# A change to a kernel

A Trainium2 kernel in raw Bass. Each change is traced through the code before it is run; then its result is given, and at the end why.

## The inputs

From the reference program:

~~~python
D_MODEL = 1024
BATCH = 1
SEQ = 256
DEPTH = 2
GRID_W = 64
CTX_LEN = 256
D_MIX = 1024
HEAD_DIM = 64
EPS = 1e-6
A_GROUPS = 4
A_WIDTH = A_GROUPS * HEAD_DIM
CHUNK = 128
B_HEADS = 8
B_KV_HEADS = 2
B_GROUP = B_HEADS // B_KV_HEADS
B_WIDTH = B_HEADS * HEAD_DIM
B_KV_WIDTH = B_KV_HEADS * HEAD_DIM
Q_BLOCK = 128
ATTN_SCALE = HEAD_DIM ** -0.5
ROPE_THETA = 10000.0
HALF_ROT = HEAD_DIM // 2
ROPE_FREQS = HALF_ROT // 2
C_HEADS = 4
C_WIDTH = C_HEADS * HEAD_DIM
M_CHUNK = 128
F_BIAS_LO = 3.0
F_BIAS_HI = 6.0
SPLIT_SIZES = (A_WIDTH, A_WIDTH, A_WIDTH,
               B_WIDTH, B_KV_WIDTH, B_KV_WIDTH, B_WIDTH,
               C_WIDTH, C_WIDTH, C_WIDTH, C_WIDTH, C_WIDTH, 4 * C_HEADS)
D_IN = 3 * A_WIDTH + 2 * B_WIDTH + 2 * B_KV_WIDTH + 5 * C_WIDTH + 4 * C_HEADS
N_MIXERS = 4
N_HEADS = D_MODEL // HEAD_DIM
RMS_EPS = 1e-6
NEG_INF = -1e30
ATTN_QBLOCK = 128
MOBA_BLOCK = 256
MOBA_TOPK = 3
MOBA_QCHUNK = 32
MLA_HEADS = N_HEADS
MLA_Q_LORA = 3 * D_MODEL // 8
def setup_inputs(seed=0):
    out = dict(first_inputs(seed))
    for name, value in second_inputs(seed + 1).items():
        if name != "x":
            out[name + "_2"] = value
    return out
def setup_inputs(seed=0):
    import zlib
    import numpy as np
    out = dict(_drawn_inputs(seed))
    spreads = {}
    factors = {'b_ada': 4.994,
     'g_norm': 6.622,
     'b_s': 8.0,
     'g_q': 8.0,
     'g_k': 8.0,
     'g_head': 8.0,
     'norm_mix_2': 5.507,
     'norm_final_2': 2.846,
     'b_q_norm_2': 8.0,
     'b_kv_norm_2': 8.0,
     'ffn_conv_b_2': 3.706}
    for name, (base, spread) in spreads.items():
        noise = np.random.default_rng([zlib.crc32(name.encode()), seed]).standard_normal(out[name].shape)
        drawn = base * np.exp(spread * noise) if base else spread * noise
        out[name] = jnp.asarray(drawn.astype(out[name].dtype))
    for name, factor in factors.items():
        out[name] = (out[name] * factor).astype(out[name].dtype)
    return out
~~~

## The kernel

This version passes the check below. Parts that the changes do not touch are left out, as marked.

~~~python
from contextlib import ExitStack
import numpy as np
import concourse.bass as bass
from concourse import mybir
F32 = mybir.dt.float32
F32R = mybir.dt.float32r
ALU = mybir.AluOpType
ACT = mybir.ActivationFunctionType
AXX = mybir.AxisListType.X
P = 128
D = 1024
KD = D // P
# ... lines 13 to 31 left out
    at = 0
# ... lines 33 to 41 left out
    at = 0
# ... lines 43 to 59 left out
    put("low", np.where(j <= i, 0, NEG))
    put("up", np.where(j >= i, 0, NEG))
    put("low01", j <= i)
    row = np.arange(P)
    gate_row, max_row = row % 64 < 16, (row % 64 >= 32) & (row % 64 < 48)
    used = (gate_row | max_row)[:, None]
    put("chunk_of", used & (row[:, None] % 16 // 4 == np.arange(4)))
    put("head_of", used & (row[:, None] % 4 == np.array(HEAD_ORDER)))
    put("row_gate", gate_row[:, None])
    put("row_one", max_row[:, None])
    put("row_sign", (gate_row.astype(np.float32) - max_row)[:, None])
    put("up01", j >= i)
    def rot(half):
        first = (j % (2 * half)) < half
        return np.where(first & (i == j + half), -1.0, 0.0) + np.where(~first & (i == j - half), 1.0, 0.0)
    put("rot16", rot(16))
    t = np.arange(SEQ)
    f16 = (np.float32(THETA) ** (-np.arange(16, dtype=np.float32) / 16)).astype(np.float32)
    d = np.arange(P) % 64
    pos = np.where(d[:, None] < 32, t[None] // GRID_W, t[None] % GRID_W).astype(np.float32)
    ang = pos * f16[d % 16][:, None]
    put("cos1", np.cos(ang))
    put("sin1", np.sin(ang))
    inv = (np.float32(THETA) ** (-np.arange(0, 64, 2, dtype=np.float32) / 64)).astype(np.float32)
    ang = t[None].astype(np.float32) * inv[np.arange(P) % 32][:, None]
    put("cos2", np.cos(ang))
    put("sin2", np.where(d[:, None] < 32, -1.0, 1.0) * np.sin(ang))
    inv = (np.float32(THETA) ** (-np.arange(0, 32, 2, dtype=np.float32) / 32)).astype(np.float32)
    ang = t[None].astype(np.float32) * inv[np.arange(P) % 16][:, None]
    put("cosm", np.cos(ang))
    put("sinm", np.sin(ang))
    return c
ADA, IN, OUT, QKV, WO_A, LAT, UQ, UKV, WO_B, FFN_ORDER = 12, 13, 4, 12, 4, 3, 3, 2, 4, 33
def ffn_order():
    order = [("gate", 0), ("up", 0)]
    for c in range(NF):
        if c + 1 < NF:
            order += [("gate", c + 1), ("up", c + 1)]
        order.append(("down", c))
    return order
IN_BLOCK = {"au": 0, "av": 1, "az": 2, "bq0": 3, "bq1": 4, "bkv": 5, "bz0": 6, "bz1": 7, "cq": 8, "ck": 9, "cv": 10,
            "co": 11, "cz": 12}
IN_NAMES = ("head0", "head1", "ck", "bq0", "bq1", "cq", "au", "av", "az", "bz0", "bz1", "cz", "co")
HEAD_ORDER = (0, 2, 1, 3)
N_CHUNKS = 2 * (ADA + IN + OUT) + QKV + WO_A + LAT + UQ + UKV + WO_B + 2 * FFN_ORDER
UQ_JOBS = ((("r0", "n0"), ("n1", "r1"), ("n2",)), (("n3", "r2"), ("n4", "n5"), ("r3",)), (("n6", "n7"),))
# ... lines 106 to 112 stand in the diff
        self.sems, self.value, self.reached, self.raiser = {}, {}, {}, {}
        self.seen, self.alias = {}, {}
    def sem(self, kind):
        if kind not in self.sems:
            self.sems[kind] = self.ctx.enter_context(self.nc.semaphore(kind))
            self.value[kind] = 0
        return self.sems[kind]
    def raises(self, key, by=1):
        sem = self.sem(key[0])
        self.value[key[0]] += by
        assert key not in self.reached, key
        self.reached[key] = self.value[key[0]]
        return sem, by
    def when(self, key):
        return self.sem(key[0]), 1 if self.known is None else self.known[key]
    def due(self, eng, *keys):
        points = []
        for key in keys:
            while not isinstance(key, list) and key in self.alias:
                key = self.alias[key]
            if isinstance(key, list):
                points += self.due(eng, *key)
            elif key is not None:
                sem, value = self.when(key)
                who = (str(eng.engine), key[0])
                if self.seen.get(who, 0) < value:
                    self.seen[who] = value
                    points.append((sem, value))
        return points
class Use:
    def __init__(self, mem, name, n, fill, free, before):
        self.mem, self.empty = mem, before
        kind = name.rstrip("0123456789")
        self.full = (f"{kind}_filled_by_{fill}", name, n)
        self.read = {who: (f"{kind}_read_by_{who}", name, n) for who in free}
        self.freed = list(self.read.values())
class Buffer:
    def __init__(self, name, mem):
        self.name, self.mem, self.n, self.before = name, mem, 0, []
    def take(self, fill, free):
        u = Use(self.mem, self.name, self.n, fill, free, self.before)
        self.n += 1
        self.before = u.freed
        return u
class Ring:
    def __init__(self, name, mems):
        self.buffers, self.n = [Buffer(f"{name}{i}", m) for i, m in enumerate(mems)], 0
# ... lines 160 to 170 left out
def program(nc, known, stream, first, con, gate_b, b_s, w_s, last_gain, out):
    with ExitStack() as ctx:
# ... lines 173 to 235 left out
        twin = [ctx.enter_context(nc.psum_tensor(f"bank{2 * i}", [P, 2, 512], F32)) for i in range(4)]
        banks = Ring("bank", [twin[i // 2][:, i % 2] for i in range(8)]).buffers
        def ring_of(buffers):
            r = Ring("", [])
            r.buffers = buffers
            return r
        GBANK = ring_of(banks[0:4])
        ABANK = ring_of(banks[4:8])
        BESIDE = ring_of(banks[2:8])
        PBANK, ORBANK = ring_of(banks[0:2]), ring_of(banks[6:8])
        SPARE = Ring("spare", [PROJ[:, 6144 + 512 * i:6656 + 512 * i] for i in range(4)])
        PAIR_SCORES = ([ring_of(banks[2:3]), ring_of(banks[3:4])], [ring_of(banks[2::-2]), ring_of(banks[3::-2])])
        PAIR_TURNED = [ring_of(banks[4:5]), ring_of(banks[5:6])]
        OPAIR = ring_of(banks[6:8])
        tile = Ring("tile", TILE)
        small, large = ring_of(tile.buffers[0:5]), ring_of(tile.buffers[5:8])
# ... lines 252 to 283 left out
        def split_hi(act, upto):
            while done["hi"] < min(2 * upto, 2 * len(split_list)):
                c, h = split_list[done["hi"] // 2], done["hi"] % 2
                for point in due(act, c.loaded):
                    act.wait_ge(*point)
                if c.s >= SPLIT:
                    for point in due(act, split_list[c.s - SPLIT].used):
                        act.wait_ge(*point)
                part = slice(h * c.n // 2, (h + 1) * c.n // 2)
                nc.scalar.activation(c.w[0][:, part], c.raw[:, part], ACT.Copy).then_inc(*raises(c.hi[h]))
                done["hi"] += 1
        def split_lo(dve, upto):
            while done["lo"] < min(2 * upto, 2 * len(split_list)):
# ... lines 297 to 323 left out
        def stage(name):
            stages.append(Stage(name))
            return stages[-1]
        LN_EXP = "natural_log_exp_and_others"
        class AdaPair:
# ... lines 329 to 332 left out
            def take(self, ring, copied_by="dve"):
                self.row, self.turned = ring.take("pe", (copied_by,)), ring.take("pe", ("dve",))
# ... lines 335 to 348 left out
            def turn(self, e):
                for point in due(e, self.row.freed, self.turned.empty, ("x0_loaded", 0)):
                    e.wait_ge(*point)
                for j, src in enumerate((2, 3, 0, 1) if self.i < 4 else range(4)):
# ... lines 353 to 384 left out
        class AdaBeside:
            def __init__(self, pairs, ring, after):
                self.pairs, self.ring, self.steps = pairs, ring, 2 * len(pairs) + 1
                self.after = after
            def take_step(self, n):
                if n % 2 == 0 and n // 2 < len(self.pairs):
                    self.pairs[n // 2].take(self.ring)
# ... lines 392 to 398 left out
            def step(self, e, who, n):
# ... lines 400 to 404 left out
                split = split_hi if who == "act" else split_lo
                if n == self.steps - 2:
                    split(e, self.after.s + 0.5)
        def start(pairs):
            s = stage("start")
            sq = [tile.take("act", ("pe",) if k % 2 else ("dve",)) for k in range(KD)]
            spare_banks = ring_of(banks[4:7])
# ... lines 412 to 414 left out
            others = ring_of([b for b in tile.buffers if b.mem is not ri.mem])
# ... lines 416 to 424 left out
            def pe(e):
# ... lines 426 to 438 left out
                for j in (*by_token, keys):
                    first.fill_part(e, j, (0,))
                pairs[1].multiply(e, 1)
                for j in by_token[0:2]:
                    first.fill_part(e, j, (1,))
                pairs[1].turn(e)
                for j in (*by_token[2:], keys):
                    first.fill_part(e, j, (1,))
                pairs[2].multiply(e, 0)
                pairs[2].multiply(e, 1)
                for j in by_token[0:3]:
                    first.fill_part(e, j, (2,))
                pairs[2].turn(e)
                for j in (by_token[3], keys):
                    first.fill_part(e, j, (2,))
                for j in (*by_token, keys):
                    first.fill_part(e, j, (3,))
                pairs[3].multiply(e, 0)
                pairs[3].multiply(e, 1)
                for j in by_token[0:2]:
                    first.fill_part(e, j, (4,))
                pairs[3].turn(e)
                for j in (*by_token[2:], keys):
                    first.fill_part(e, j, (4,))
                for k in range(5, KD):
                    for j in (*by_token, keys):
                        first.fill_part(e, j, (k,))
# ... lines 466 to 492 left out
            def act(e):
# ... lines 494 to 510 left out
                split_hi(e, 0.5)
                act_operand(e, 0)
                split_hi(e, 1)
                pairs[1].copy_rows(e, "act")
                act_operand(e, 1)
                split_hi(e, 1.5)
                pairs[2].copy_rows(e, "act")
                split_hi(e, 2)
# ... lines 519 to 521 left out
                split_hi(e, 3)
# ... lines 523 to 562 left out
        def norm(name, src, nk, n, width, ready, gain, shift=None, dst=0, op_free=None, in_place=False,
# ... lines 564 to 570 left out
            spare = banks[0].take("pe", ("pe",))
            ri = tile.take("act", ("dve",))
            others = ring_of([b for b in tile.buffers if b.mem is not ri.mem])
            tmp = [] if in_place else [others.take("dve", ("act", "dve")) for _ in range(nk)]
            parts = [(v, slice(256 * v, 256 * (v + 1))) for v in range(nv)]
            def act_sum(e):
# ... lines 577 to 580 left out
                if not in_place and name != "norm0":
                    split_hi(e, ahead)
# ... lines 583 to 589 left out
            def act_operand(e):
                split_hi(e, ahead)
# ... lines 592 to 661 left out
        class SquareSum:
# ... lines 663 to 672 left out
            def add(self, e, ks):
                for k in ks:
# ... lines 675 to 728 left out
        def scaled_operand(name, src, nk, gain, ready, op_free, lo, dst=0, summed=None, gain_ready=None, given_by=None):
            s = Piece()
            s.ahead = len(split_list) + 2
            def act(e, ks=range(nk)):
                for point in due(e, op_free, gain_ready):
                    e.wait_ge(*point)
                for k in ks:
# ... lines 736 to 741 left out
            def dve(e, ks=range(nk)):
                for point in due(e, op_free, gain_ready):
                    e.wait_ge(*point)
                for k in ks:
# ... lines 746 to 751 left out
            if given_by is not None:
                given_by.gives = s
                s.act, s.dve = (lambda e, ks=(nk - 2, nk - 1), f=f: f(e, ks) for f in (act, dve))
# ... lines 755 to 784 left out
        class Job:
            def __init__(self, parts, who, evict, turn=None):
                self.parts, self.who, self.evict, self.turn = parts, who, evict, turn
                self.after_first = None
                self.ring = self.op_block = None
                self.head, self.frees_head = None, False
        def product(name, jobs, op_block, bank=None):
            s = stage(name)
            s.limit = None
            for j in jobs:
                j.u = (j.ring or bank or GBANK).take("pe", (j.who,))
# ... lines 796 to 805 left out
            def fill_bank(e, j):
                for point in due(e, j.u.empty):
                    e.wait_ge(*point)
                for n, (c, o, nk, pair) in enumerate(j.parts):
                    for point in due(e, c.lo):
                        e.wait_ge(*point)
                    for k in range(nk):
                        for point in due(e, (j.op_block or op_block)(k)):
                            e.wait_ge(*point)
                        w, x = pair(k)
                        mm = products(o(j.u.mem), w, x, k == 0, k == nk - 1)
                    if n == 0 and j.after_first is not None:
                        j.after_first(e)
                if j.turn is not None:
                    t, rows, width = j.turn
                    for point in due(e, t.full, ("x0_loaded", 0)):
                        e.wait_ge(*point)
                    for b in range(TT):
                        mm = nc.tensor.transpose(j.u.mem[:, width * b:width * (b + 1)],
                                                 t.mem[rows, P * b:P * (b + 1)], ident[rows, rows])
                mm.then_inc(*raises(j.u.full))
            def fill_part(e, j, ks):
                for k in ks:
                    for n, (c, o, nk, pair) in enumerate(j.parts):
                        weights = c.lo[k // 4] if j.head is None else j.head[k // 4].lo[k % 4 // 2]
                        for point in due(e, j.u.empty, weights, op_block(k)):
                            e.wait_ge(*point)
                        w, x = pair(k)
                        mm = products(o(j.u.mem), w, x, k == 0 and n == 0, k == nk - 1, skip=len(j.parts) > 1)
                if j.frees_head and ks[-1] == 3:
                    mm.then_inc(*raises(j.head[0].used))
                if ks[-1] == nk - 1:
                    mm.then_inc(*raises(j.u.full))
            def empty_bank(e, who, j, ahead=True):
                if j.who == who:
                    for point in due(e, j.u.full):
                        e.wait_ge(*point)
                    j.evict(e, j.u)
                if ahead:
                    split_next(e, who, j)
            def split_next(e, who, j):
                if j.frees_head:
                    split_ahead(e, who, j.head[1].s + 1 + SPLIT)
                for c, *_ in j.parts:
                    if c is not None and c.used == j.u.full:
                        split_ahead(e, who, c.s + 1 + SPLIT)
            def split_ahead(e, who, upto):
                if s.limit is not None:
# ... lines 854 to 860 stand in the diff
                for i, j in list(enumerate(jobs))[s.begun:]:
                    empty_bank(e, "act", j)
                    if s.gives is not None and i:
                        s.gives.act(e, range(2 * i - 2 if i > s.begun else 0, 2 * i))
            def dve(e):
                split_ahead(e, "dve", first.s + SPLIT)
                for i, j in list(enumerate(jobs))[s.begun:]:
                    empty_bank(e, "dve", j)
                    if s.gives is not None and i:
# ... lines 870 to 876 stand in the diff
            s.done = [k for j in jobs for k in j.u.freed]
            s.block = lambda k: jobs[k * len(jobs) // KD].u.freed
            return s
        def cols(c, k, lo, n, width=256):
            return tuple(w[:, k * width + lo:k * width + lo + n] for w in c.w)
        def op(k, lo, n):
            return (OPH[:, k, lo:lo + n], OPL[:, k, lo:lo + n])
        def fm_jobs(c, n, who, evict, first_token=0, order=range(KD)):
            def part(t, at):
                return (c, lambda m: m[:, at:at + n], KD,
                        lambda k: (cols(c, order[k], t * P, P), op(order[k], first_token, n)))
            if n == T:
                return [Job([part(t, 0)], who, lambda e, u, t=t: evict(e, u, t, u.mem[:])) for t in range(2)]
            return [Job([part(0, 0), part(1, n)], who,
                        lambda e, u: evict(e, u, None, u.mem[:].rearrange("p (t n) -> p t n", n=n)))]
        def tm_parts(c, lo, n, tts, at=0, first_token=0):
            return [(c, lambda m, i=i: m[:, at + i * n:at + (i + 1) * n], KD,
                     lambda k, tt=tt: (op(k, first_token + tt * P, P), cols(c, k, lo, n))) for i, tt in enumerate(tts)]
        def fill(who, e, t, ins_out, ins_in, u):
            for point in due(e, t.empty):
                e.wait_ge(*point)
            copy_out(who, ins_out, ins_in).then_inc(*raises(t.full))
        def copy_out(who, ins_out, ins_in, func=ACT.Copy, scale=1.0):
            if who == "act":
                return nc.scalar.activation(ins_out, ins_in, func, scale=scale)
            return nc.vector.tensor_copy(ins_out, ins_in)
        def projections(l, op_block, chunks_in):
            n = T if l == 0 else SEQ
            cs = dict(zip(IN_NAMES, chunks_in))
            s = Piece()
            def to(at, who, func=ACT.Copy, tokens=n):
                def evict(e, u, t, view):
                    dst = proj(at, 2)[:, :, 0:tokens] if t is None else proj(at + t)[:, 0, :]
                    copy_out(who, dst, view, func).then_inc(*raises(u.read[who]))
                return evict
            halves = [cs["head0"], cs["head1"]]
            for c in halves:
                c.n = WIDE
            def head(k, lo, n):
                at = k % 4 * HEAD + lo
                return tuple(w[:, at:at + n] for w in halves[k // 4].w)
            keys = Job([(None, lambda m: m[:], KD, lambda k: (head(k, 0, P), op(k, 0, T)))], "dve",
                       lambda e, u: nc.vector.tensor_copy(proj(KB)[:, 0, :], u.mem[:]).then_inc(*raises(u.read["dve"])))
            def evict_tokens(e, u, tt):
                for point in due(e, ("va_ones_set",)):
                    e.wait_ge(*point)
# ... lines 923 to 930 left out
            q = [j for i in range(2) for j in fm_jobs(cs[f"bq{i}"], n, "dve", to(QB + 2 * i, "dve"))]
            ck = fm_jobs(cs["ck"], T, "act", to(CK, "act", tokens=T))
            cq = fm_jobs(cs["cq"], n, "act", to(CQ, "act"))
            au = fm_jobs(cs["au"], n, "act", to(AU, "act", ACT.Gelu_apprx_tanh))
# ... lines 935 to 938 left out
            az = fm_jobs(cs["az"], n, "act", to(AZ, "act", ACT.Silu))
            bz = [j for i in range(2) for j in fm_jobs(cs[f"bz{i}"], n, "act", to(BZ + 2 * i, "act", ACT.Silu))]
            cz = fm_jobs(cs["cz"], n, "act", to(CZ, "act", ACT.Silu))
            co = fm_jobs(cs["co"], n, "act", to(CO, "act", ACT.Sigmoid))
            first_jobs = cv + [keys]
            for j, bank in zip(first_jobs, (*banks[0:4], banks[7])):
                j.ring = ring_of([bank])
            p = product(f"proj{l}", first_jobs + ck + q + cq + au + av + az + bz + cz + co, op_block, PBANK)
            p.pe = p.act = p.dve = None
            s.product, s.used = p, p.used
            s.jobs = {"keys": keys}
            for name, jobs in (("q", q), ("ck", ck), ("cv", cv), ("cq", cq), ("au", au), ("av", av), ("az", az),
                               ("bz", bz), ("cz", cz), ("co", co)):
                s.jobs.update({f"{name}_{i}": j for i, j in enumerate(jobs)})
# ... lines 953 to 976 left out
            def filled_together(names):
                jobs, st = [s.jobs[name] for name in names], stage(f"proj{l}_together")
                ahead = jobs[0].head[1].s + 2
                st.act = lambda e: split_hi(e, ahead)
                st.dve = lambda e: split_lo(e, ahead)
                def pe(e):
                    for k in range(KD):
                        for j in jobs:
                            p.fill_part(e, j, (k,))
# ... lines 986 to 989 left out
        class HeadNorms:
            def __init__(self, l, pr, last_scored):
                self.l, self.last_scored, self.ring = l, last_scored, BESIDE
# ... lines 993 to 1005 left out
            def scale(self, b):
                l, (at, m, g, ready), st = self.l, self.blocks[b], stage(f"qk{self.l}_scale")
                t, tot = self.t[b], self.ring.take("pe", ("act",))
# ... lines 1009 to 1063 left out
            def rotate(self, b):
                l, (at, m, g, ready), st, t = self.l, self.blocks[b], stage(f"q{self.l}_rotate"), self.t[b]
                turned = self.ring.take("pe", ("dve",))
# ... lines 1067 to 1086 left out
        class CausalPairs:
# ... lines 1088 to 1092 left out
            def take_step(self, n):
                what, p = n
                if what == "score":
                    self.S[p] = [b.take("pe", ("act",)) for b in banks[2:4]]
                    self.E[p] = [b.take("act", ("pe",)) for b in tile.buffers[2 * (p % 4):2 * (p % 4) + 2]]
                    self.E[p][0].freed[:] = [self.E[p][1].read["pe"]]
                if what == "turn":
                    self.T[p] = [b.take("pe", (self.turned_by,)) for b in banks[4:6]]
# ... lines 1101 to 1107 left out
            def pe_step(self, e, n):
                what, p = n
                if what == "score":
# ... lines 1111 to 1113 left out
                    for i, heads in enumerate(pairs_):
                        for b in range(2):
                            at, n = (0, P) if b == 0 else (P, SEQ)
                            for r, (q, k) in enumerate(heads):
# ... lines 1118 to 1150 left out
            def dve_step(self, e, what, p):
                if what == "max":
# ... lines 1153 to 1159 left out
                    for b, (at, n) in enumerate(((0, P), (P, SEQ))):
# ... lines 1161 to 1176 left out
            def act_step(self, e, what, p):
                if what == "exp":
                    for b, (at, n) in enumerate(((0, P), (P, SEQ))):
# ... lines 1180 to 1199 left out
            def pool_step(self, e, n):
                what, p = n
                if what == "norm":
                    for point in due(e, ("sum_inverted", self.name, p)):
                        e.wait_ge(*point)
                    for r in range(2):
                        for b, (at, n) in enumerate(((0, P), (P, SEQ))):
# ... lines 1207 to 1333 left out
        def attend_step(name, kind, what, n):
            st = stage(name)
            if kind == "split_hi":
# ... lines 1337 to 1352 left out
        def weights_ahead(upto):
            st = stage("weights_ahead")
            st.act = lambda e: split_hi(e, upto)
            st.dve = lambda e: split_lo(e, upto)
        class Gmlp:
            def __init__(self, l, pr, ws_key):
                self.l, self.pr, self.ws_key = l, pr, ws_key
                self.ring = BESIDE if l == 0 else OPAIR
# ... lines 1361 to 1415 left out
            def mix(self):
                st, l = stage(f"gmlp{self.l}_mix"), self.l
                self.bank = [self.ring.take("pe", ("dve",)) for _ in range(2)]
# ... lines 1419 to 1450 left out
        class Recurrent:
# ... lines 1452 to 1704 left out
            def begin(self, tt):
                st, l = stage(f"chunk{self.l}_begin"), self.l
                u = self.units[tt] = Piece()
                u.D = [banks[2 + d].take("pe", ("dve",)) for d in range(2)]
                u.S = [banks[4 + r].take("pe", ("dve",)) for r in range(2)]
                u.I = [banks[6 + r].take("pe", ("dve",)) for r in range(2)]
# ... lines 1711 to 1765 left out
            def finish(self, tt):
                st, l, u = stage(f"chunk{self.l}_finish"), self.l, self.units[tt]
                A = [banks[2 + r].take("pe", ("dve",)) for r in range(2)]
# ... lines 1769 to 1827 left out
        class RecurrentOut:
            def __init__(self, l, pr, last):
                self.l, self.pr, self.last = l, pr, last
                self.ring = BESIDE if l == 0 else ring_of(banks[4:6])
# ... lines 1832 to 1871 left out
            def turn(self):
                st, l = stage(f"recurrent{self.l}_turn"), self.l
                self.bank = [self.ring.take("pe", ("dve",)) for _ in range(2)]
# ... lines 1875 to 1881 left out
                        mm.then_inc(*raises(self.bank[j].full))
                self.ready = [self.bank[j].freed if l else [("c_gated", l, j)] for j in range(2)]
                st.pe = pe
            def join_gates(self):
                st, l, n = stage(f"recurrent{self.l}_gates"), self.l, self.n
                def pool(e):
                    for point in due(e, self.pr.ready("cz", "co")):
                        e.wait_ge(*point)
                    for j in range(2):
                        z, o = proj(CZ + j)[:, 0, 0:n], proj(CO + j)[:, 0, 0:n]
                        nc.gpsimd.tensor_tensor(z, z, o, ALU.mult).then_inc(*raises(("c_gates", l, j)))
                st.pool = pool
            def give(self):
                st, l = stage(f"recurrent{self.l}_given"), self.l
                def dve(e):
                    for j in range(2):
                        for point in due(e, self.bank[j].full):
                            e.wait_ge(*point)
                        nc.vector.tensor_scalar(self.h[j], self.bank[j].mem[:, 0:self.n], vec("g_head", 2 * l + j), None,
                                                ALU.mult).then_inc(*raises(self.bank[j].read["dve"]))
                st.dve = dve
            def gate(self, js=(0, 1)):
                st, l, n = stage(f"recurrent{self.l}_gate"), self.l, self.n
                def dve(e):
                    for j in js:
                        z = proj(CZ + j)[:, 0, 0:n]
                        for point in due(e, self.bank[j].full if l else self.bank[j].freed, ("c_gates", l, j)):
                            e.wait_ge(*point)
                        if l:
                            nc.vector.scalar_tensor_tensor(z, self.bank[j].mem[:, 0:n], vec("g_head", 2 * l + j), z,
                                                           ALU.mult, ALU.mult).then_inc(*raises(self.bank[j].read["dve"]))
                        else:
                            nc.vector.tensor_tensor(z, z, self.h[j], ALU.mult).then_inc(*raises(("c_gated", l, j)))
                st.dve = dve
        def w_out_product(l, cs, op_block, gate):
            n = T if l == 0 else SEQ
            jobs = []
            for i, c in enumerate(cs):
                def evict(e, u, t, view, i=i):
                    blocks = ((2 * i + t, view),) if t is not None else tuple((2 * i + b, view[:, b]) for b in range(2))
                    for point in due(e, gate):
                        e.wait_ge(*point)
                    todo = [(f, v, m) for f, m in blocks for v in range(n // 256)]
                    for j, (f, v, m) in enumerate(todo):
                        q = slice(256 * v, 256 * v + 256)
                        x = X[:, f, q]
# ... lines 1928 to 1935 stand in the diff
            jobs = []
            for i, c in enumerate(cs):
                def evict(e, u, t, view, i=i):
                    x = X[:, 2 * i:2 * i + 2, 0:SEQ]
                    nc.vector.tensor_tensor(x, view, x, ALU.add).then_inc(*raises(u.read["dve"]))
                jobs += fm_jobs(c, SEQ, "dve", evict, lo)
            s = product(name, jobs, op_block, PBANK)
            s.limit = cs[-1].s + 3
            return s
        class Parts:
            def __init__(self, product):
                self.product = product
            def take_step(self, n):
                pass
            def pe_step(self, e, n):
                i, ks = n
                if ks is not None:
                    self.product.fill_part(e, self.product.jobs[i], ks)
            def step(self, e, who, n):
                i, ks = n
                if ks is None:
                    self.product.empty_bank(e, who, self.product.jobs[i])
            def pool_step(self, e, n):
                pass
        class Jobs:
            def __init__(self, product, apart=False):
                self.product, self.apart = product, apart
            def take_step(self, n):
                pass
            def pe_step(self, e, n):
                what, i = n
                if what == "fill":
                    self.product.fill_bank(e, self.product.jobs[i])
                if what == "together":
                    for k in range(KD):
                        for j in i:
                            self.product.fill_part(e, self.product.jobs[j], (k,))
            def step(self, e, who, n):
                what, i = n
                if what == who:
                    self.product.empty_bank(e, who, self.product.jobs[i], ahead=who == "act" or not self.apart)
                if what == "low" and who == "dve":
                    self.product.split_next(e, who, self.product.jobs[i])
            def pool_step(self, e, n):
                pass
        def in_turn(s, plan, first):
# ... lines 1982 to 1999 left out
        def moba_qkv(op_block, columns_ready, lo):
# ... lines 2001 to 2003 left out
            for name, c in zip(QKV_ORDER, take(QKV)):
                i = 4 * "qkv".index(name[0]) + int(name[1])
                if i < 8:
                    who = "act"
                    scale = HD ** -0.5 if i < 4 else 1.0
                    jobs += fm_jobs(c, SEQ, who, lambda e, u, t, v, i=i, who=who, scale=scale: copy_out(who, view[:, 2 * i:2 * i + 2, :], v, scale=scale).then_inc(*raises(u.read[who])), lo)
# ... lines 2010 to 2018 left out
            s = product("moba_qkv", jobs, op_block, PBANK)
            s.pe = s.act = s.dve = None
            s.at = {name: i for i, name in enumerate(QKV_ORDER)}
# ... lines 2022 to 2111 left out
        def ffn(l, wo, op_free, lo, hidden):
            total = PairedSquares(f"ffn{l}")
            operand = scaled_operand(f"ffn{l}", x_block, KD, lambda k: vec("norm_ffn", KD * l + k), wo.block, op_free,
                                     lo, summed=total, given_by=wo)
            op_block = operand.block
# ... lines 2117 to 2120 left out
            order = [(what, c, take(1)[0]) for what, c in ffn_order()]
            first = order[0][2]
            by = {(what, c): ch for what, c, ch in order}
            acc = [b.take("pe", ("dve",)) for b in banks[4:8]]
# ... lines 2125 to 2137 left out
            def wide(e, u, ch):
                for point in due(e, u.empty, ch.lo):
                    e.wait_ge(*point)
                for t in range(2):
                    for k in range(KD):
                        for point in due(e, op_block(k)):
# ... lines 2144 to 2162 left out
            def by_token(e, c, ch):
                if c == 0:
                    for point in due(e, [a.empty for a in acc]):
                        e.wait_ge(*point)
                    for i, a in enumerate(acc):
# ... lines 2168 to 2172 left out
                for i, a in enumerate(acc):
# ... lines 2174 to 2181 left out
            def pe(e):
                both = [(g[0], by["gate", 0]), (up[0], by["up", 0])]
                for k in range(KD):
                    for u, ch in both:
                        for point in due(e, u.empty, ch.lo[k // 4], op_block(k)):
# ... lines 2187 to 2193 left out
                for what, c, ch in order[2:]:
# ... lines 2195 to 2202 left out
            def act(e):
                operand.act(e)
                nc.scalar.preload_act_table_set(LN_EXP)
                split_hi(e, first.s + 4)
                inverse_root(e, f"ffn{l}", r, total.tot.mem[:, 0:SEQ], 1.0 / D, total.full, total.tot.read["act"])
                for c in range(NF):
                    j = 2 * c
                    split_hi(e, by["gate", c].s + (3 if c else 4))
# ... lines 2211 to 2217 left out
                    split_hi(e, by["up", c].s + 3)
# ... lines 2219 to 2225 left out
                    split_hi(e, by["up", c].s + 4)
                nc.scalar.preload_act_table_set(LN_EXP)
                split_hi(e, by["down", NF - 1].s + 3)
                for i in range(1, 4 if l == 0 else 1):
                    s.gives.act(e, (2 * i - 2, 2 * i - 1))
            def dve(e):
# ... lines 2232 to 2272 left out
                for i, a in enumerate(acc if l == 0 else ()):
# ... lines 2274 to 2293 left out
        def mla_latent(op_block, lo):
            jobs = []
            for i, c in zip((2, 1, 0), take(LAT)):
                def evict(e, u, t, v, i=i):
# ... lines 2298 to 2300 left out
                jobs += fm_jobs(c, SEQ, "act", evict, lo)
            s = product("mla_latent", jobs, op_block)
# ... lines 2303 to 2307 left out
        def mla_q(which, factor_ready):
            jobs, at = [], sum(UQ_BLOCKS[:which.start])
            nbs = UQ_BLOCKS[which]
            for c, nb in zip(take(len(nbs)), nbs):
                for a in range(0, nb, 2):
# ... lines 2313 to 2316 left out
                    def evict(e, u, at=at, m=m):
# ... lines 2318 to 2323 left out
                    jobs.append(Job(parts, "dve", evict))
                    at += m
            return jobs
        def mla_k(factor_ready):
            c, = take(1)
            jobs = []
            for a in range(0, 8, 2):
                parts = [(c, lambda m, j=j: m[:, j * SEQ:(j + 1) * SEQ], 2,
                          lambda k, b=a + j: (cols(c, k, b * P, P, 1024), op(3 + k, 0, SEQ))) for j in range(2)]
                def evict(e, u, a=a):
# ... lines 2334 to 2338 left out
                jobs.append(Job(parts, "dve", evict))
# ... lines 2340 to 2385 left out
        for i, at in enumerate(((None, area[0]), (area[1], area[2]), (area[3], area[4]), (None, None))):
# ... lines 2387 to 2392 left out
        for l in range(2):
# ... lines 2394 to 2401 left out
            pr.product.limit = len(split_list)
            if l == 0:
                nm.first, early = pr.product, []
                ada = [take(2, False) for _ in range(ADA // 2 + 2)]
            wo_chunks = take(OUT)
            if l:
                pr.product.limit = wo_chunks[0].s + 1
# ... lines 2409 to 2412 left out
            if l == 0:
# ... lines 2414 to 2441 left out
                order, fill_ = (2, 3, 0, 1), ["au_0", "au_1", "av_0", "av_1", "az_0", "az_1", "bz_0", "bz_1", "bz_2",
                                              "bz_3", "cz_0", "cz_1", "co_0", "co_1"]
            else:
# ... lines 2445 to 2478 left out
                order, fill_ = (0, 1), ["az_0", "bz_0", "bz_1", "cz_0", "co_0"]
            left = iter(fill_)
            hn.ring = ring_of(banks[4:6])
            b = 0 if l == 0 else 2
            for tt in order:
# ... lines 2484 to 2493 left out
                job(next(left))
                b += 1
            hn.ring = BESIDE
            hn.rotate(3)
            mo = RecurrentOut(l, pr, rc.last)
            mo.square()
            if l == 0:
                gm.centre()
                job("bz_2")
                mo.scale()
                gm.square()
                job("bz_3")
                mo.turn()
                gm.scale()
                job("cz_0")
                gm.mix()
                job("cz_1")
                gm.gate()
                mo.give()
                between = {0: lambda: job("co_0"), 1: lambda: job("co_1"), 2: mo.join_gates}
                after = {3: lambda: mo.gate((0,)), 4: lambda: mo.gate((1,))}
            else:
                after = {}
                gm.scale()
                mo.scale()
                between = {0: lambda: (job("co_0"), gm.mix(), mo.turn(), mo.join_gates(), at.invert_first(), gm.gate()), 1: mo.gate,
                           4: lambda: weights_ahead(wo_chunks[0].s + 1)}
            kinds = ((0, 0, 4), (SEQ, 2, 2)) if l == 0 else ((0, 0, 4),)
            blocks = [(p, q0 + qt * P, kb0, nkb) for p in range(4) for q0, kb0, nkb in kinds for qt in range(2)]
            at = HeadPairs(f"attn{l}", blocks,
                           lambda p, hn=hn, pr=pr: [hn.k_ready, hn.q_ready[p], pr.values, pr.ready("bz")], LAG, PAIR_SCORES[l])
            at.last_outs = {at.n - 2: banks[2], at.n - 1: banks[3]} if l == 0 else {at.n - 3: banks[2], at.n - 2: banks[3]}
            m = T if l == 0 else SEQ
            y_keys = [[] for _ in range(8)]
            sp = SplitOperand(f"y{l}", [proj(b)[:, 0, 0:m] for b in
                                        (AU, AU + 1, BZ, BZ + 1, BZ + 2, BZ + 3, CZ, CZ + 1)], m, y_keys, pr.used)
            split_at = {2: 0, 3: 1, 5: 6, 6: 7} if l == 0 else {2: 0, 3: 1, 4: 6, 5: 7}
            per = at.n // 4
            for p in range(4):
                split_at[min(per * (p + 1) + LAG + 2, at.steps - 1)] = 2 + p
            if l == 0:
                room = [proj(i)[:, 0, :] for i in (CK, CK + 1)]
                beside_pairs = [AdaPair(0, 4 + i, ada[i], room[i]) for i in range(2)]
                beside_pairs += [AdaPair(1, i, ada[2 + i], room[i % 2]) for i in range(ADA // 2)]
                mod = AdaBeside(beside_pairs, PBANK, wo_chunks[0])
                for p in beside_pairs:
# ... lines 2540 to 2546 stand in the diff
                if j in between:
# ... lines 2548 to 2553 stand in the diff
                if j in after:
                    after[j]()
                if l == 0 and j == at.n + 1:
                    weights_ahead(wo_chunks[0].s + 1)
                if j == at.steps - 1 - l:
                    weights_ahead(wo_chunks[0].s + 2)
            gm_mixed[l] = gm.mixed
            for k in range(2):
                y_keys[k].append(gm.ready[k])
                y_keys[6 + k] += mo.ready[k]
            for j, (p, *_) in enumerate(blocks):
                y_keys[2 + p] += at.O[j].freed
# ... lines 2566 to 2571 stand in the diff
            return X[:, k, 0:SEQ]
        def plain_norm(name, gains, k0, ready, op_free, in_place=False):
            return norm(name, x_block, KD, SEQ, D, ready, lambda v, k: vec(gains, k0 + k), op_free=op_free,
                        in_place=in_place)
        low, high = 0, SEQ
        class Extra:
            def __init__(self, pes, acts, dves, pools={}):
                self.pes, self.acts, self.dves, self.pools = pes, acts, dves, pools
            def take_step(self, n):
                pass
            def pe_step(self, e, n):
                if n in self.pes:
                    self.pes[n](e)
            def step(self, e, who, n):
                todo = self.acts if who == "act" else self.dves
                if n in todo:
                    todo[n](e)
            def pool_step(self, e, n):
                if n in self.pools:
                    self.pools[n](e)
        def row_norm(ff):
            s = stage("last_norm")
            part, bias, inv = (STAT[:, i, 0, 0:4] for i in range(3))
            def act(e):
                for point in due(e, ("eps_set",)):
                    e.wait_ge(*point)
                for i, a in enumerate(ff.acc):
                    for point in due(e, ff.given[i], tile.buffers[i].before):
                        e.wait_ge(*point)
                    nc.scalar.activation(TILE[i], a.mem[:], ACT.Square, accum_out=part[:, i:i + 1]).then_inc(
                        *raises(("row_squares", i)))
                    if i % 2:
                        t = i // 2
                        for point in due(e, ("row_bias", t), ("row_squares", i)):
                            e.wait_ge(*point)
                        nc.scalar.activation(inv[:, t:t + 1], part[:, i:i + 1], ACT.Ln, bias=bias[:, t:t + 1],
                                             scale=1.0 / D).then_inc(*raises(("row_log", t)))
                        e.wait_ge(*when(("row_log", t)))
                        nc.scalar.activation(inv[:, t:t + 1], inv[:, t:t + 1], ACT.Exp, scale=-0.5).then_inc(
                            *raises(("row_factor", t)))
                for point in due(e, ("rows_gained",), ("row_factor", 1)):
                    e.wait_ge(*point)
                nc.scalar.activation(ROWS[2], ROWS[2], ACT.Copy, scale=inv[:, 1:2]).then_inc(
                    *raises(("rows2_normed",)))
            def dve(e):
                for t in range(2):
# ... lines 2618 to 2634 left out
        def normalised_stage(name, operand, rest_act, rest_dve, rest_pool):
            s = stage(name)
            def act(e):
                operand.act(e)
                split_hi(e, operand.ahead)
# ... lines 2640 to 2646 left out
        op0 = scaled_operand("norm_mix0", x_block, KD, lambda k: GFM[:, k:k + 1], x_ready, None, high,
                             summed=sum1, gain_ready=[("gain_product",)], given_by=wo)
        sum2 = PairedSquares("norm_mix0", ("dve",))
        fbank = ABANK.take("pe", ("dve",))
        def first_final_act(e):
            for i, block in enumerate((ident, con_("low"))):
# ... lines 2653 to 2692 left out
        at = CausalPairs("moba", [lambda p, r: (qkv.qk[rows(r), p, :], qkv.qk[rows(r), 8 + p, :])],
                         lambda b, h: qkv.v[:, b, h * HD:(h + 1) * HD],
                         lambda p: [rt.ready[p // 2], rt.ready[4 + p // 2]], lambda p: qkv.v_ready[p // 2],
                         "act", "dve", low)
        swap_before = {first_qkv + qkv.at[name] + 6: i for i, name in enumerate(f"{c}{g}" for c in "qk" for g in range(4))}
        moba = stage("moba")
        wo = added("moba_out", take(WO_A), at.block, low)
        wo.begun, beside, qkv_jobs = 2, Parts(wo), Jobs(qkv)
# ... lines 2701 to 2704 left out
        W = lambda i, ks: [(beside, (i, ks))]
# ... lines 2706 to 2719 left out
        ff = ffn(0, wo, qkv.used, high, low)
# ... lines 2721 to 2740 left out
        def latent_operand(*which):
            def act(e):
                for total, operand, ks in which:
                    for k in ks:
# ... lines 2745 to 2747 left out
                    operand.act(e, ks)
            def dve(e):
                for total, operand, ks in which:
                    operand.dve(e, ks)
# ... lines 2752 to 2778 left out
        for j in mk + mv:
            j.op_block = opkv.block
        kind = {"K": mk, "Q": mq, "V": mv}
        order = [kind[name[0]][int(name[1])] for name in MLA_ORDER]
        mj = product("mla_jobs", order, opq.block, PBANK)
        mj.pe = mj.act = mj.dve = None
        alias[("mla_columns",)] = fbank2.read["dve"]
        job_of = {name: i for i, name in enumerate(n for names in UQ_JOBS for n in names)}
        block_of = {name: i for i, name in enumerate(n for names in UQ_JOBS for job in names for n in job)}
# ... lines 2788 to 2792 left out
        at = CausalPairs("mla", [lambda p, r: (QN[rows(r), block_of[f"n{p}"], :], KN[rows(r), p, :]),
                                 lambda p, r: (QN[few_rows(p, r), block_of[f"r{p // 2}"], :], lat(5)[few_rows(p, r)])],
                         lambda b, h: V3[:, b, h * HD:(h + 1) * HD],
                         lambda p: [given[f"n{p}"], rq.ready[p // 2], mk[p // 2].u.freed, ("shared_key_given",)],
                         lambda p: [mv[2 * (p // 4) + t].u.freed for t in range(2)], "dve", "pe", high)
        mla = stage("mla")
        wo = added("mla_out", take(WO_B), at.block, high)
        wo.begun, beside = 2, Parts(wo)
# ... lines 2801 to 2808 left out
        W = lambda i, ks: [(beside, (i, ks))]
# ... lines 2810 to 2824 left out
        ff = ffn(1, wo, mj.used, low, high)
# ... lines 2826 to 2891 left out
def lay_out(i):
# ... lines 2893 to 2902 left out
        at = [256 * IN_BLOCK[name] for name in ("bkv", "cv")] + [256 * IN]
# ... lines 2904 to 2907 left out
    for l in range(2):
# ... lines 2909 to 2917 left out
        s.append(blocks(a["w_out"][l], 256))
# ... lines 2919 to 2971 left out
~~~

## The check

Each version is built for the chip and then run in the instruction-level simulator with its race detector on. The run must end, and the outputs must be finite and agree with the reference within bounds. A version can fail by a data race, a semaphore race, a deadlock, NaN or inf, wrong values, a read of memory that it has not written, or a refusal by the build. The simulator fills memory that was never written with NaN and refuses most reads of bytes that still belong to an earlier tile.

## Change 1, to the kernel above

~~~diff
--- before.py
+++ after.py
@@ -106,7 +106,7 @@
 MLA_ORDER = ("K0", "Q0", "K1", "Q1", "K2", "K3", "Q2", "Q3", "V0", "V1", "Q4", "V2", "Q5", "V3", "Q6")
 UQ_BLOCKS = tuple(sum(len(job) for job in names) for names in UQ_JOBS)
 LAG = 2
-Y_ORDER = (0, 1, 6, 7, 2, 3, 4, 5)
+Y_ORDERS = ((0, 1, 2, 3, 6, 7, 4, 5), (0, 1, 6, 7, 2, 3, 4, 5))
 class Signals:
     def __init__(self, nc, ctx, known):
         self.nc, self.ctx, self.known = nc, ctx, known
@@ -854,7 +854,9 @@
                     upto = min(upto, s.limit)
                 (split_hi if who == "act" else split_lo)(e, upto)
             def pe(e):
-                for j in jobs[s.begun:]:
+                if s.opened:
+                    fill_part(e, jobs[0], range(s.opened, KD))
+                for j in jobs[max(s.begun, 1 if s.opened else 0):]:
                     fill_bank(e, j)
             def act(e):
                 split_ahead(e, "act", first.s + SPLIT)
@@ -870,7 +872,7 @@
                         s.gives.dve(e, range(2 * i - 2 if i > s.begun else 0, 2 * i))
             s.gives = None
             s.pe, s.act, s.dve = pe, act, dve
-            s.begun = 0
+            s.begun = s.opened = 0
             s.fill_bank, s.fill_part, s.empty_bank, s.split_next, s.jobs = fill_bank, fill_part, empty_bank, split_next, jobs
             s.split_first = lambda e, who: split_ahead(e, who, first.s + SPLIT)
             s.used = [j.u.full for j in jobs][-1:]
@@ -1928,8 +1930,12 @@
                         ins = nc.vector.scalar_tensor_tensor(x, m[:, q], MOD[:, l, 2 * KD + f, v:v + 1], x, ALU.mult,
                                                              ALU.add)
                         ins.then_inc(*raises(u.read["dve"] if j == len(todo) - 1 else ("x_part_added", l, f, v)))
-                jobs += fm_jobs(c, n, "dve", evict, order=Y_ORDER)
-            s = product(f"w_out{l}", jobs, lambda k: op_block(Y_ORDER[k]))
+                jobs += fm_jobs(c, n, "dve", evict, order=Y_ORDERS[l])
+            if l == 0:
+                for i, j in enumerate(jobs):
+                    j.ring = ring_of([banks[(i + 1) % 4 if i % 4 < 2 else i % 4]])
+            s = product(f"w_out{l}", jobs, lambda k: op_block(Y_ORDERS[l][k]))
+            s.opened = 0 if l else 4
             s.limit = cs[-1].s + 3
             return s
         def added(name, cs, op_block, lo):
@@ -2540,7 +2546,12 @@
                     if p.i == 5:
                         gate_made[p.l] = p
                 gain_made = [k for p in beside_pairs if p.l == 1 and p.i < 4 for k in p.made()]
+            opening = {}
+            def open_output(ks, opening=opening):
+                stage("w_out0_open").pe = lambda e: opening["product"].fill_part(e, opening["product"].jobs[0], ks)
             for j in range(at.steps):
+                if l == 0 and j == at.n + 1:
+                    stage("weights_ahead").act = lambda e, upto=wo_chunks[0].s + 1: split_hi(e, upto)
                 if j in split_at:
                     attend_step(f"attn{l}_split_hi", "split_hi", sp, split_at[j])
                 attend_step(f"attn{l}_heads", "heads", at, j)
@@ -2548,6 +2559,8 @@
                     between[j]()
                 if l == 0 and j < mod.steps:
                     attend_step(f"attn{l}_chunk", "chunk", mod, j)
+                if l == 0 and j in (at.n, at.n + 1):
+                    open_output((0,) if j == at.n else (1, 2, 3))
                 attend_step(f"attn{l}_late", "late", at, j)
                 if j in split_at:
                     attend_step(f"attn{l}_split_lo", "split_lo", sp, split_at[j])
@@ -2566,6 +2579,7 @@
             kdup_read[0] = at.S[-1][1].full
             stage("tables").act = lambda e: nc.scalar.preload_act_table_set(LN_EXP)
             wo = w_out_product(l, wo_chunks, sp.block, gate_made[l].made())
+            opening["product"] = wo
             x_ready = wo.block
             op_free = wo.used
         def x_block(k):
~~~

### Trace

1. The hunks in order.
- `Y_ORDERS` replaces `Y_ORDER`. Layer 0 gets (0,1,2,3,6,7,4,5) and layer 1 keeps the old order.
- `product.pe` finishes job 0 with `fill_part(e, jobs[0], range(s.opened, KD))`, then calls `fill_bank` from job 1.
- `s.opened` starts at 0.
- `w_out_product` uses `Y_ORDERS[l]`, picks single banks per job for layer 0, and sets `s.opened` to 4.
- The attention loop adds an ACT-only `weights_ahead` at j = at.n + 1, and PE stages that fill k = 0 at j = at.n and k = 1, 2, 3 at j = at.n + 1.
- `opening["product"] = wo` is set after the loop.

2. Counts. Layer 0 has `kinds` of two entries, so `blocks` is 4 * 2 * 2 = 16. Hence at.n = 16, and the opening stages sit at j = 16 and 17. `OUT` is 4 chunks. With n == T, `fm_jobs` gives two jobs a chunk, each with one part, so there are 8 jobs with nk = 8.

3. Is the permutation consistent between weights, operand and waits? `part` reads `cols(c, order[k], ...)` and `op(order[k], ...)`, so weight block and operand block move together. The wait is `op_block(Y_ORDERS[l][k])` with the same table. k = 0..3 gives blocks 0,1,2,3 and k = 4..7 gives 6,7,4,5. Every block occurs once, so the sum is complete.

4. Does `fill_part` wait for the right half of the weights? It waits on `c.lo[k // 4]`. `split_hi` splits by `slice(h * c.n // 2, (h + 1) * c.n // 2)`, and `cols` places block b at 256 * b. With eight blocks the first half holds 0..3, exactly the blocks at k = 0..3. The second half holds 4..7, and k = 4..7 reads 6,7,4,5. The old order would have read block 6 at k = 2 behind `lo[0]`; the new layer-0 table closes that.

5. Is `lo[0]` of the first output chunk made before the PE needs it? `AdaBeside` has 8 pairs, so steps = 17. `if n == self.steps - 2: split(e, self.after.s + 0.5)` fires at n = 15 on both ACT and DVE, and `self.after` is `wo_chunks[0]`. The bound is 2s + 1 halves, so half 0 is split at j = 15. The PE asks at j = 16. Satisfied.

6. Are the operand blocks ready? `split_at` is {2:0, 3:1, 5:6, 6:7}. With per = 4 and LAG = 2, the added entries are 8:2, 12:3, 16:4, and the last at min(20, at.steps - 1):5. Block 0 (j = 2) is needed at 16. Blocks 1, 2, 3 (j = 3, 8, 12) are needed at 17. `split_lo` of those steps also precedes. Blocks 4 and 5 are read only in the final `range(4, 8)`, behind their own waits. The body of `SplitOperand` is left out, but the index used for the wait equals the index read.

7. Bank choice, from `(i + 1) % 4 if i % 4 < 2 else i % 4`:
- i = 0 → 1, i = 1 → 2, i = 2 → 2, i = 3 → 3.
- i = 4 → 1, i = 5 → 2, i = 6 → 2, i = 7 → 3.

Bank 0 is never used, and bank 2 is taken twice in a row. Does job 2 overwrite job 1? `Buffer.take` stores the earlier use's `freed` as `empty`, and `fill_bank` starts with `due(e, j.u.empty)`. Job 2 therefore waits for job 1's DVE read. Can that wait close a cycle? DVE evicts job 0, then job 1, needing `u.full`, `gate` and X, none of which comes from job 2. ACT and DVE wait for a chunk's `used` only after its last job, and chunk 0's last job is job 1, already issued. The cost is a stall.

8. Job 0 in bank 1 is opened in the middle of the loop, while its take happens after the loop. Does any use taken earlier still run later? `mod` uses `PBANK`, banks 0 and 1, with its last take at n = 14 and last step at 16. The chunk stage for j = 16 is created before `open_output`, so the last turn precedes on PE. Layer-0 scores use banks 2 and 3, turned blocks 4 and 5, outputs 6 and 7 with `last_outs` on 2 and 3. The `PBANK` jobs co_0 and co_1 ran at j = 0 and 1. So the previous holder of bank 1 is a pair of `mod`, and `due(e, j.u.empty, ...)` waits for its DVE read.

9. Can that wait hang? DVE reaches chunk 16 after its heads step 16 and needs PE's turn, issued before the opening. Later PE work such as late 16 is in a later stage. The bodies of the attention steps are left out; the printed stage order gives no edge back to the opening.

10. Does the accumulation survive the gap? `start` is true only at k == 0 and n == 0, and the stop comes at k == 7. The Trainium skill's PSUM page says a starting matmul clears written-bits only over its own bank and the quadrants written. PE work between uses banks 2 to 7, and no `mod` step follows j = 16, so bank 1's bits stay set. k = 1..7 adds to the first product.

11. Is job 0 signalled once? In (0,) and (1, 2, 3), `ks[-1]` is 0 and 3, not 7, and `frees_head` is False, so there is no increment. `range(4, 8)[-1]` is 7, raising `u.full` once. PE's loop starts at max(0, 1) = 1. ACT and DVE start at `s.begun` = 0, so job 0 is evicted. Increments stay in PE issue order, and the skill's TensorE page says matmuls complete in program order, which suits the shared bank semaphore.

12. The new ACT stage at j = 17 splits half 1 of chunk 0, behind `c.loaded` and the slot's earlier `used`. It writes columns disjoint from those PE reads. The existing `weights_ahead` later finds `done["hi"]` reached, and DVE still does the low half. No increment is doubled or lost.

13. Names and later rings. The stage lambda looks up `opening["product"]` when stages are emitted, after `opening["product"] = wo`, and the dict is bound as a default. Layer 1 never calls `open_output`. `GBANK` loses 8 takes, a multiple of its 4 buffers, so its later rotation is unchanged. A later user of bank 0 waits on the last pair of `mod`. No printed use of `Y_ORDER` remains; left-out lines cannot be checked.

14. Weighing. No fault was followed to an end. The doubled bank 2 is odd but ordered by `due(e, j.u.empty)`. The riskiest new access is the early matmul into bank 1, closed by `due(e, j.u.empty, weights, op_block(k))` and by the ending of `mod` at step 16. The forecast is that the version passes.

Verdict before the run: it passes the check (chance of passing: 87 in 100).

### Result

The version passed the check. It also gave the right result on a Trainium2 chip.

## Why change 1 passed

A near version deadlocked:

~~~text
DeadlockException: Deadlock detected!
simulate(): machine quiescent with 11 timeline(s) still parked — deadlock:
  Core 0: ACT waits for PE, PE waits for ACT.
  Core 0: ACT is stuck at I-9024 (Activation, kernel.py:903): bank_filled_by_pe (Sem116) is 149 and must be >= 151. PE I-2184 (Matmult, kernel.py:1250) would add 1, but comes 18 instructions after I-2164, where PE is stuck; 252 more instructions would add to it.
[cut]
~~~

From that version to this one:

~~~diff
--- before.py
+++ after.py
@@ -2548,5 +2548,5 @@
                 gain_made = [k for p in beside_pairs if p.l == 1 and p.i < 4 for k in p.made()]
             opening = {}
-            def open_output(ks):
+            def open_output(ks, opening=opening):
                 stage("w_out0_open").pe = lambda e: opening["product"].fill_part(e, opening["product"].jobs[0], ks)
             for j in range(at.steps):
~~~

The easiest place to break was Python's name binding. `opening = {}` stands inside `for l in range(2):`, so layer 1 rebinds the name to a second dict, in which `opening["product"] = wo` stores layer 1's product. The `pe` lambdas made for layer 0 only run later, when the stages are emitted. They must still reach layer 0's dict, and `def open_output(ks, opening=opening):` fixes that dict when layer 0's function is defined. Filling it later is harmless, because the same object is mutated.

The near version has `def open_output(ks):`, so its lambdas find the last `opening`. Layer 0's opening stages then call `fill_part` on layer 1's job 0. Its waits, `due(e, j.u.empty, weights, op_block(k))`, ask for a bank, weights and operand blocks of layer 1, while PE still owes layer 0's work. The message fits: PE is stuck at I-2164, and ACT at I-9024 needs `bank_filled_by_pe` at 151 but sees 149, with I-2184 behind the stuck PE instruction. It does not name the semaphore PE waits on; one of those layer-1 waits is likely.

The rule comes from the code and Python's closure semantics. With layer 0's product bound, `lo[0]` covers blocks 0 to 3 and the start and stop of the accumulation stay in one bank.

The trace in hindsight. The forecast was right. Step 13 touched the deciding line: "the dict is bound as a default". It did not state that `opening = {}` is rebound for each layer, nor what a late lookup would select, so the main risk was closed only in part. Step 14 ranked the matmul into bank 1 as riskiest and missed that binding. Recounted and correct: 17 `mod` steps, banks 1, 2, 2, 3, the half split at j = 15, and 8 takes off `GBANK`. Steps 6 and 9 rested on left-out bodies of `SplitOperand` and the attention steps. The result settles for this build the doubts about a cycle at the opening and about leftover uses of `Y_ORDER`.

To carry over. When a stage callback built inside a per-layer Python loop runs after the loop, check that each name it reads is bound to that layer's object; a rebound dict can make one layer's stage issue another layer's work and waits.
